# A change to a kernel

A Trainium2 kernel in raw Bass. Each change is traced through the code before it is run; then its result is given, and at the end why.

## The inputs

From the reference program:

~~~python
D_MODEL = 1024
BATCH = 1
SEQ = 256
DEPTH = 1
N_META = 16
D_MIX = D_MODEL
D_HYENA = D_MIX // 2
D_HGRN = D_MIX - D_HYENA
HYENA_ORDER = 2
SHORT_CONV = 3
FILTER_EMB = 33
FILTER_BANDS = (FILTER_EMB - 1) // 2
FILTER_HIDDEN = 64
DECAY_TARGET = 1e-2
FAST_DECAY_PCT = 0.3
SLOW_DECAY_PCT = 1.5
HGRN_HEAD_DIM = 128
HGRN_HEADS = D_HGRN // HGRN_HEAD_DIM
CHUNK = 64
N_GROUPS = 8
EXPERTS_PER_GROUP = 8
N_EXPERTS = N_GROUPS * EXPERTS_PER_GROUP
TOP_K = 2
D_EXPERT = D_MODEL // 2
MOE_BLOCK = 128
D_HYENA_PROJ = (HYENA_ORDER + 1) * D_HYENA
D_HGRN_PROJ = 5 * D_HGRN
D_IN_PROJ = D_HYENA_PROJ + D_HGRN_PROJ
EPS = 1e-6
DEPTH_2 = 2
N_MEM = 256
N_BRANCH = 5
BRANCH_WIDTH = D_MODEL // 2
N_HEADS = 4
HEAD_DIM = BRANCH_WIDTH // N_HEADS
SB_BLOCK = 128
GMLP_BLOCK = 128
GM_GROUPS = 4
CONV_WIDTH = 4
ROPE_BASE = 10000.0
_first_inputs = second_inputs
_narrow_inputs = second_inputs
_drawn_inputs = setup_inputs
def setup_inputs(seed=0):
    out = dict(first_inputs(seed))
    for name, value in second_inputs(seed + 1).items():
        if name != "x":
            out[name + "_2"] = value
    return out
def setup_inputs(seed=0):
    import zlib
    import numpy as np
    out = dict(_drawn_inputs(seed))
    spreads = {}
    factors = {'lb_bwd': 4.615,
     'b_fgate_2': 26.088,
     'hgrn_norm': 3.975,
     'filt_freq': 3.375,
     'hyena_norm': 2.772,
     'norm_ffn': 3.011}
    for name, (base, spread) in spreads.items():
        noise = np.random.default_rng([zlib.crc32(name.encode()), seed]).standard_normal(out[name].shape)
        drawn = base * np.exp(spread * noise) if base else spread * noise
        out[name] = jnp.asarray(drawn.astype(out[name].dtype))
    for name, factor in factors.items():
        out[name] = (out[name] * factor).astype(out[name].dtype)
    return out
~~~

## The kernel

This version passes the check below. Parts that the changes do not touch are left out, as marked.

~~~python
import math
from contextlib import ExitStack
import numpy as np
import concourse.bass as bass
from concourse import mybir
F32 = mybir.dt.float32
I32 = mybir.dt.int32
ALU = mybir.AluOpType
ACT = mybir.ActivationFunctionType
AX = mybir.AxisListType.X
P = 128
D = 1024
# ... lines 13 to 61 left out
HEAD_SUMS = ((4, 0), (4, 1), (2, 1), (6, 0))
# ... lines 63 to 71 left out
OUT_BANK = (2, 1, 0, 5, 0, 1, 0, 1)
# ... lines 73 to 92 left out
def shape_constants():
# ... lines 94 to 96 left out
    c.add("ones", np.ones((P, P)))
# ... lines 98 to 118 left out
    earlier = np.zeros((P, SEQ))
# ... lines 120 to 221 left out
def norm_sum(pe, ones, squares, n, out, done):
    for k in range(n):
        last = pe.matmul(out, ones, squares[:, k, :], start=(k == 0), stop=(k == n - 1))
# ... lines 225 to 228 left out
def build_program(nc, d, spot):
    with ExitStack() as ctx:
# ... lines 231 to 240 left out
        ps = ctx.enter_context(nc.psum_tensor("ps", [P, 8, 512], F32))
        lay = Layout(arena)
        n_const = sum(w for _, w in spot["shape"].values())
        const = lay.take(n_const)
        param1 = lay.take(sum(w for _, w in spot["first"].values()))
# ... lines 246 to 249 left out
        w_param2 = sum(w for _, w in spot["layer"].values())
# ... lines 251 to 259 left out
        ident, ones, eps = C("ident"), C("ones"), C("eps")
# ... lines 261 to 286 left out
        class Plan:
            def __init__(self, l, unit_base, job_base):
# ... lines 289 to 300 left out
                for _ in range(2):
# ... lines 302 to 330 left out
        n_lc = sum(w for _, w in spot["late"].values())
# ... lines 332 to 391 left out
        x_sum = [la.take(4, P) for _ in range(4)]
# ... lines 393 to 395 left out
        y_sum = [la.take(2, P) for _ in range(4)]
        u11, u21, u22 = (la.take(HALF) for _ in range(3))
# ... lines 398 to 403 left out
        def P2(l, name, i=0, rows=P, row=0):
            at, w = spot["layer"][name]
            return param2[row:row + rows, l * w_param2 + at + i:l * w_param2 + at + i + 1]
        def LC(name):
            at, w = spot["late"][name]
            return late[:, at:at + w]
        def job_done(eng, j):
            eng.wait_ge(sem("job"), j + 1)
        def evacuated(eng, j):
            if j >= 0:
                eng.wait_ge(sem(f"job_out{j % 2}"), j // 2 + 1)
        w3_in = [nc.alloc_semaphore(f"w3_in{i}") for i in range(6)]
        def bank_of(name, j):
            return (4 if name == "gm_v" else 0) + j % 2
        def unit_evacuated(eng, plan, name):
            last = 1 if name in ON_TOKENS else 3
            if plan.step[name] == 1:
                evacuated(eng, plan.job(name, last - 1))
            evacuated(eng, plan.job(name, last))
        def unit_slot(u):
            key = unit_key[u]
            return ring[:, SLOT2[key], :] if key < RING2 else ring[:, key, :] if key < RING - 1 else early[:, :]
        def layer_unit(sp, u):
            sp.dma_start(unit_slot(u), d["w_layers"][u]).then_inc(w3_in[unit_key[u]], 16)
        def unit_loaded(eng, u):
            eng.wait_ge(w3_in[unit_key[u]], 16 * unit_nth[u])
        def gate_blocks(plan, b):
            lo, hi = (unit_slot(plan.merge_unit + 3 * b + i).rearrange("p (k n) -> p k n", n=D) for i in range(2))
            return lo[:, :, 0:HALF], lo[:, :, HALF:D], hi[:, :, 0:HALF], hi[:, :, HALF:D]
        def up_blocks(plan, b):
            t = unit_slot(plan.merge_unit + 3 * b + 2).rearrange("p (k n) -> p k n", n=D)
            return t[:, 0:2, 0:HALF], t[:, 0:2, HALF:D], t[:, 2:4, 0:HALF], t[:, 2:4, HALF:D]
        def quarters(x):
            n = x.shape[1] // 2
            return x[:, 0:n, 0:P], x[:, n:2 * n, 0:P], x[:, 0:n, P:SEQ], x[:, n:2 * n, P:SEQ]
        branch_y = {4: ("xa_y", NH), 0: ("sb_y", NH), 1: ("ml_y", 1), 3: ("rt_y", 1), 2: ("gm_y", 1)}
        def layers_sync(sp):
            for plan in plans:
                l, names = plan.l, plan.merge_unit - plan.unit_base
                def used(gates, ups=0):
                    if gates > 0:
                        sp.wait_ge(sem("gate_prod"), 7 * NBR * l + gates)
                    if ups > 0:
                        sp.wait_ge(sem("up_prod"), 7 * NBR * l + ups)
                for i in range(names):
                    if l == 0 and i < RING2:
                        continue
                    if i >= RING2:
                        job_done(sp, plan.job_ends[i - RING2] - 1)
                    elif i == 0:
                        sp.wait_ge(sem("gate_prod"), 7 * NBR * l - 2)
                    else:
                        sp.wait_ge(sem("up_prod"), 7 * NBR * l)
                    layer_unit(sp, plan.unit_base + i)
                    if i == 8:
                        if l:
                            sp.wait_ge(sem("gate_prod"), 7 * NBR * l)
                        layer_unit(sp, plan.merge_unit + 1)
                job_done(sp, plan.job_ends[names - 3] - 1)
                layer_unit(sp, plan.merge_unit)
                job_done(sp, plan.job_ends[names - 2] - 1)
                layer_unit(sp, plan.merge_unit + 2)
                job_done(sp, plan.job_ends[names - 1] - 1)
                layer_unit(sp, plan.merge_unit + 5)
                sp.wait_ge(sem("rt_h"), NH * (l + 1))
                layer_unit(sp, plan.merge_unit + 4)
                sp.wait_ge(sem("rt_y"), l + 1)
                layer_unit(sp, plan.merge_unit + 3)
                for b in range(2, NBR):
                    used(7 * (b - 2) + 5)
                    layer_unit(sp, plan.merge_unit + 3 * b)
                    used(7 * (b - 1), 7 * (b - 1))
                    layer_unit(sp, plan.merge_unit + 3 * b + 1)
                    layer_unit(sp, plan.merge_unit + 3 * b + 2)
                used(7 * (NBR - 2) + 5)
                layer_unit(sp, plan.out_unit)
                used(7 * (NBR - 1))
                layer_unit(sp, plan.out_unit + 1)
            out = d["out"].rearrange("(k p) t -> p k t", p=P)
            for k in range(0, KD, 2):
# ... lines 484 to 489 stand in the diff
                def w(name, per, k):
                    pe.wait_ge(sem(name), l * per + k)
                def unit_in(u):
                    unit_loaded(pe, u)
                def strip(name, s, lhs=an):
                    u = plan.unit_at[name]
                    if s == 0:
                        unit_in(u)
                    t = unit_slot(u).rearrange("p (s k m) -> p s k m", s=4, k=KD)
                    j = job(name, s)
                    evacuated(pe, j - 2)
                    for k in range(KD):
                        if (name, s) == ("sb_q", 0):
                            w("pre_n", KD, k + 1)
                        last = pe.matmul(ps[:, j % 2, 0:SEQ], t[:, s, k, :], lhs[:, k, :], start=(k == 0), stop=(k == KD - 1))
                    last.then_inc(sem("job"), 1)
                def on_tokens(name, m, lhs=an):
                    u = plan.unit_at[name]
                    if m == 0:
                        unit_in(u)
                    t = unit_slot(u).rearrange("p (s k m) -> p s k m", s=4, k=KD)
                    j = job(name, m)
                    if name != "sb_v":
                        evacuated(pe, j - 2)
                    for k in range(KD):
                        last = pe.matmul(ps[:, bank_of(name, j), :], lhs[:, k, m * P:(m + 1) * P], t[:, :, k, :], start=(k == 0), stop=(k == KD - 1))
                    last.then_inc(sem("job"), 1)
# ... lines 517 to 522 stand in the diff
                    w("x_gain", KD, k + 1)
                    for m in range(2):
                        last = pe.matmul(ps[:, bank_of("gm_v", m), :], x_gain[:, k, m * P:(m + 1) * P], t[:, :, k, :], start=(k == 0), stop=(k == KD - 1))
                        if k == KD - 1:
                            last.then_inc(sem("job"), 1)
                w("pre_sum", 1, 1)
                last = pe.matmul(ps[:, 3, 0:SEQ], ones, an[:, 0, :], start=True, stop=True)
                if l == 0:
                    last = pe.matmul(ps[:, 3, SEQ:2 * SEQ], ones, post_sq[:, 0, :], start=True, stop=True)
                last.then_inc(sem("ss_pre"), 1)
                on_tokens("sb_v", 0, x_gain)
                w("pre_r", 1, 1)
                for m in range(2):
                    last = pe.matmul(ps[:, 2, m:m + 1], rstd[0:1, m * P:(m + 1) * P], ones[0:1, 0:1], start=True, stop=True)
                last.then_inc(sem("col_ps"), 1)
                on_tokens("sb_v", 1, x_gain)
                project("sb_q")
                project("sb_k")
                def causal_pair(out, lhs, rhs):
                    pe.matmul(out[:, 0:SEQ], lhs(0), rhs[:, 0:SEQ], start=True, stop=True)
                    return pe.matmul(out[:, SEQ:3 * P], lhs(1), rhs[:, P:SEQ], start=True, stop=True)
                def causal_sum(out, lhs, weights):
                    pe.matmul(out, lhs(0), weights[:, 0:SEQ], start=True, stop=False, skip_group_check=True)
                    return pe.matmul(out[:, P:SEQ], lhs(1), weights[:, SEQ:3 * P], start=False, stop=True, skip_group_check=True)
                def sb_logits(hd):
                    if hd >= 2:
                        w("sb_zc", NH, hd - 1)
                    causal_pair(ps[:, 2 + hd % 2, :], lambda kt: sb_k[:, hd, kt * P:(kt + 1) * P], sb_q[:, hd, :]).then_inc(sem("sz_ps"), 1)
                unit_evacuated(pe, plan, "sb_k")
                w("pre_col", 1, 1)
                sb_logits(0)
                w("gm_n", 1, 1)
                for g in range(4):
                    for nb in range(2):
                        last = pe.matmul(ps[:, 6 + g // 2, (g % 2) * SEQ + nb * P:(g % 2) * SEQ + (nb + 1) * P], gm_v[:, nb, g * P:(g + 1) * P],
                                         gm_ws[:, g, :], start=True, stop=True)
                last.then_inc(sem("gm_ps"), 1)
                unit_evacuated(pe, plan, "sb_v")
                w("gm_mix", 4, 4)
                for hd in range(NH):
                    if hd + 1 < NH:
                        sb_logits(hd + 1)
                    strip("sb_z", hd)
                    w("sb_sp", NH, hd + 1)
                    bank = ps[:, 4 + hd % 2, :]
                    pe.matmul(bank[:, 0:3 * P], C("notbefore"), sb_sp, start=True, stop=False, skip_group_check=True)
                    pe.matmul(bank[:, P:SEQ], ones, sb_sp[:, SEQ:3 * P], start=False, stop=True, skip_group_check=True).then_inc(sem("sr_ps"), 1)
                    strip("xa_q", hd)
                    w("sb_e", NH, hd + 1)
                    if hd >= 2:
                        w("sb_y", NH, hd - 1)
                    causal_sum(ps[:, 6 + hd % 2, 0:SEQ], lambda kt: sb_v[:, kt, hd * P:(hd + 1) * P], sb_w).then_inc(sem("so_ps"), 1)
                mk, mv = (mem_k1, mem_v1) if l else (mem_k0, mem_v0)
                def xa_logits(hd):
                    if hd >= 2:
                        w("xa_e", 2 * NH, 2 * hd - 2)
                    for st in range(2):
                        last = pe.matmul(ps[:, 2 + hd % 2, st * SEQ:(st + 1) * SEQ], xa_q[:, hd, st * P:(st + 1) * P], mk[:, hd, :], start=True, stop=True)
                    last.then_inc(sem("xl_ps"), 1)
                unit_evacuated(pe, plan, "xa_q")
                w("sb_y", NH, NH)
                xa_logits(0)
                project("xa_z")
                for hd in range(NH):
                    if hd + 1 < NH:
                        xa_logits(hd + 1)
                    strip("ml_q", hd)
                    w("xa_p", NH, hd + 1)
                    if hd >= 2:
                        w("xa_t", NH, hd - 1)
                    for st in range(2):
                        for mt in range(2):
                            last = pe.transpose(ps[:, 4 + hd % 2, mt * SEQ + st * P:mt * SEQ + (st + 1) * P],
                                                xa_l[:, hd % 2, st, mt * P:(mt + 1) * P], ident)
                    last.then_inc(sem("xt_ps"), 1)
                    strip("ml_k", hd)
                    w("xa_t", NH, hd + 1)
                    if hd >= 2:
                        w("xa_y", NH, hd - 1)
                    for mt in range(2):
# ... lines 603 to 632 left out
                for hd in range(NH):
# ... lines 634 to 640 left out
                    causal_sum(ps[:, 4 + hd % 2, SEQ:2 * SEQ], lambda kt: ones, ml_w[:, hd % 2, :]).then_inc(sem("mo_ps"), 1)
# ... lines 642 to 672 left out
                def product(bank, lhs, rhs, first, done):
                    n = lhs.shape[1]
                    for k in range(n):
                        last = pe.matmul(ps[:, bank, :], lhs[:, k, :], rhs[:, k, :], start=(first and k == 0), stop=(k == n - 1), skip_group_check=True)
                    last.then_inc(sem(done), 1)
                def turn(tt, half, bank):
                    for c in range(4):
                        at = half * HALF + c * P
                        last = pe.transpose(ps[:, bank, c * P:(c + 1) * P], merged[:, tt, at:at + P], ident)
# ... lines 682 to 753 left out
                def out_rows(i, rows):
                    t = unit_slot(plan.out_unit + i // 4).rearrange("p (s k m) -> p s k m", s=4, k=KD)
                    bank, first, ends = OUT_BANK[i], rows[0] in (0, 4) and (i >= 4 or rows[0] == 4), rows[-1] == KD - 1 if i >= 4 else rows[-1] == 3
                    for k in rows:
                        last = pe.matmul(ps[:, bank, 0:SEQ], t[:, i % 4, k, :], turned[:, k, :], start=(first and k == rows[0]),
# ... lines 759 to 779 left out
                pe.matmul(ps[:, 2, 0:SEQ], ones, post_sq[:, 0, :], start=True, stop=False)
                w("post_sq", KD, KD)
                pe.matmul(ps[:, 2, 0:SEQ], ones, post_sq[:, KD - 1, :], start=False, stop=True).then_inc(sem("ss_post"), 1)
        def layers_act(act):
# ... lines 784 to 786 left out
            for plan in plans:
# ... lines 788 to 838 left out
                def sb_softplus(hd):
# ... lines 840 to 846 left out
                    act.activation(sb_sp, sb_sp, ACT.Ln, bias=ones[:, 0:1]).then_inc(sem("sb_ln"), 1)
# ... lines 848 to 877 left out
                link(act.activation(wide_flat, wide_flat, ACT.Ln, bias=ones[:, 0:1]))
# ... lines 879 to 882 left out
                act.activation(ml_g[0:4, 2, :], ml_g[0:4, 2, :], ACT.Ln, bias=ones[0:4, 0:1]).then_inc(sem("mg_l"), 1)
# ... lines 884 to 935 left out
                def sigmoid(b, i, tile):
                    w("gate_m", Q, 4 * b + i + 1)
                    link(act.activation(tile, tile, ACT.Ln, bias=ones[:, 0:1]))
                    act.activation(tile, tile, ACT.Exp, scale=-1.0).then_inc(sem("gate_r"), 1)
                def turn(i, tt, half, bank):
                    w("turn_ps", 4, i + 1)
                    act.copy(turned[:, 4 * half:4 * half + 4, tt * P:(tt + 1) * P], ps[:, bank, :].rearrange("p (c t) -> p c t", t=P)).then_inc(sem("turned"), 1)
# ... lines 943 to 987 left out
        def layers_dve(dve):
            vc = Chain(dve, sem("dve_layer_chain"))
            link, tick = vc.link, vc.tick
            link(dve.tensor_scalar(mean_of, ones, 1.0 / P, None, ALU.mult))
            for plan in plans:
# ... lines 993 to 1225 left out
                def add_product(b, i, tile, bank, product, copied, done):
                    w(product, G, 7 * b + (2, 4, 7)[i])
                    w(copied, U, 3 * b + (1, 3, 2)[i])
                    dve.tensor_tensor(tile, ps[:, bank, :], tile, ALU.add).then_inc(sem(done), 1)
# ... lines 1230 to 1319 left out
        vt = [m1.take(HALF) for _ in range(NCH - 1)]
# ... lines 1321 to 1333 left out
        f_rel, f_cum, f_q, f_kk = (m5.take(2, T) for _ in range(4))
# ... lines 1335 to 1387 left out
        def _(sp):
# ... lines 1389 to 1481 left out
        def _(pe):
# ... lines 1483 to 1535 left out
            for o in range(2):
                bank = [spectrum_bank(o, i) for i in range(5)]
                for i in range(4):
                    if o == 1 and i >= 1:
                        pe.wait_ge(sem("odd_part"), 1) if i == 2 else pe.wait_ge(sem("spectrum"), 2 if i == 1 else 4)
                    pe.matmul(ps[:, bank[i], :], basis[:, i, :], filt[:, i % 2, 2 * (i // 2) + o, :], start=True, stop=False)
                for i in range(4):
                    last = pe.matmul(ps[:, bank[i], :], tail_basis[32 * i:32 * i + 32, :], filt[32 * i:32 * i + 32, 2, 2 * (i // 2) + o, :],
# ... lines 1544 to 1547 left out
                for tt in range(3):
                    rows = P if tt < 2 else 32
                    for i, sine in enumerate((0, 1, 1, 0)):
                        last = pe.matmul(ps[32 * i:32 * i + 32, bank[4], :], rest_basis[0:rows, sine, tt, :],
# ... lines 1552 to 1612 left out
            def head_sum(hd):
                bank, half = HEAD_SUMS[hd]
                pe.wait_ge(sem("sq_head"), hd + 1)
                pe.matmul(ps[:, bank, half * SEQ:(half + 1) * SEQ], ones, head_sq[:, hd, :], start=True, stop=True).then_inc(sem("ss_head"), 1)
# ... lines 1617 to 1624 left out
            for it in range(2 * NH):
# ... lines 1626 to 1646 left out
                if it == 2 * NH - 1:
                    pe.wait_ge(sem("sq_hy"), 1)
                    norm_sum(pe, ones, hyena_sq, 4, ps[:, 2, 0:SEQ], sem("ss_hy"))
# ... lines 1650 to 1699 left out
            def token_squares():
                pe.wait_ge(sem("sum_ffn"), 1)
                pe.wait_ge(sem("sq_ffn"), KD)
                for i, squares in enumerate((token_sq, out_sq[:, KD - 1, :])):
                    for tt in range(2):
                        last = pe.matmul(ps[:, 7, tt:tt + 1], squares[:, tt * P:(tt + 1) * P], ones[:, 0:1],
                                         start=(i == 0 and tt == 0), stop=(i == 1), skip_group_check=True)
                last.then_inc(sem("ss_ffn"), 1)
            def tokens_turned():
                for n, bank in enumerate((3, 6, 4, 5)):
                    tt, half = n % 2, n // 2
                    for c in range(4):
                        last = pe.transpose(ps[:, bank, c * P:(c + 1) * P], an[:, 4 * half + c, tt * P:(tt + 1) * P], ident)
                    last.then_inc(sem("xn_ps"), 1)
            pe.wait_ge(sem("sum_mem"), 1)
            pe.matmul(ps[:, 7, 0:SEQ], ones, mem_sq[0][:, 0, :], start=True, stop=True).then_inc(sem("ss_mem"), 1)
# ... lines 1716 to 1745 left out
            pe.matmul(ps[:, 7, NE:2 * NE], ones, chosen[:, 0, :], start=True, stop=False)
            pe.matmul(ps[:, 7, NE:2 * NE], C("before"), chosen[:, 1, :], start=False, stop=True)
            pe.matmul(ps[:, 7, 2 * NE:3 * NE], ones, chosen[:, 0, :], start=True, stop=False)
            pe.matmul(ps[:, 7, 2 * NE:3 * NE], ones, chosen[:, 1, :], start=False, stop=True).then_inc(sem("slots_ps"), 1)
# ... lines 1750 to 1755 left out
                last.then_inc(sem("scatter_ps"), 1)
            def expert_weights(it, v, first, tail):
                s = FIRST_SLOT.get(v) if first else (v + 2) % RING
                if tail and v in (9, 11):
                    pe.wait_ge(sem("tail9" if v == 9 else "tail11_0"), 16)
                elif not first:
                    pe.wait_ge(sem(f"w2_in{s // 2 * 2}"), it * 32 + (v // RING + 1) * 16)
                elif v == 3:
                    pe.wait_ge(sem("spot_in"), 16)
                    return spot_w
                elif v == 11:
                    pe.wait_ge(sem("early_in"), 16)
                    pe.sem_inc(sem("w2_in0"), 16)
                    return early[:, :]
                else:
                    pe.wait_ge(sem(f"w2_in{s}"), 32 if v >= 7 else 16)
                return ring[:, s, :]
            def expert_group(it, mem_job=None, tail=False):
                if mem_job == 0:
                    pe.wait_ge(sem("xn"), 4)
                    pe.wait_ge(sem("first_hot"), 1)
                else:
                    pe.wait_ge(sem("onehot"), it + 1)
                    pe.wait_ge(sem("scattered"), 4 * it)
                for k in range(KD):
                    for tt in range(2):
                        last = pe.matmul(ps[:, 4 + k // 4, (k % 4) * P:(k % 4 + 1) * P], xn[:, tt, k * P:(k + 1) * P],
                                         onehot[:, tt, :], start=(tt == 0), stop=(tt == 1))
                last.then_inc(sem("gather_ps"), 1)
                if mem_job == 0:
                    pe.wait_ge(sem("onehot"), 1)
                for tt in range(2):
                    last = pe.transpose(ps[:, 7, tt * P:(tt + 1) * P], weighted[:, tt, :], ident)
                last.then_inc(sem("back_ps"), 1)
                for v in range(8):
                    if v in (0, 2):
                        pe.wait_ge(sem("xg"), 2 * it + 1 + v // 2)
                    w = expert_weights(it, v, mem_job == 0, tail).rearrange("p (k e n) -> p k e n", k=2, n=FE)
                    for k in range(2):
                        for e in range(GRP):
                            last = pe.matmul(ps[CAP * e:CAP * (e + 1), v // 4, :], xg[:, (v % 4) * 2 + k, CAP * e:CAP * (e + 1)],
                                             w[:, k, e, :], start=(v % 4 == 0 and k == 0), stop=(v % 4 == 3 and k == 1))
                    last.then_inc(sem("unit_free"), 1)
                    if v == 3 and mem_job == 0:
                        pe.sem_inc(sem("mem_ps"), 1)
                    elif v == 3 and mem_job is not None:
                        l, n = mem_job // (NH + 2), mem_job % (NH + 2)
                        pe.wait_ge(sem(f"in_mem_w{n // NH}"), 16 * (l + 1))
                        pe.wait_ge(sem(f"mem_t{l}"), KD)
                        tokens = an if l else mem_t0
                        t = mem_w[n // NH].rearrange("p (s k m) -> p s k m", s=4, k=KD)
                        for k in range(KD):
                            if n < NH:
                                last = pe.matmul(ps[:, 6, 0:SEQ], t[:, n, k, :], tokens[:, k, :], start=(k == 0), stop=(k == KD - 1))
                            else:
                                m = n - NH
                                last = pe.matmul(ps[:, 6, :], tokens[:, k, m * P:(m + 1) * P], t[:, :, k, :], start=(k == 0), stop=(k == KD - 1))
                        last.then_inc(sem("mem_ps"), 1)
                pe.wait_ge(sem("mid"), it + 1)
                if mem_job is not None:
                    pe.wait_ge(sem("mem_kv"), mem_job + 1)
                for c in range(FE // P):
                    last = pe.transpose(ps[:, 6, c * P:(c + 1) * P], mid[:, c * P:(c + 1) * P], ident)
                last.then_inc(sem("mid_ps"), 1)
                pe.wait_ge(sem("mid_t"), it + 1)
                for v in range(8, 12):
                    if v > 8:
                        scatter(it, v - 9)
                    w = expert_weights(it, v, mem_job == 0, tail).rearrange("p (c e n) -> p c e n", c=4, n=SEQ)
                    q = v - 8
                    for c in range(4):
                        if tail and v == 11 and c == 2:
                            pe.wait_ge(sem("tail11_1"), 16)
                        for e in range(GRP):
                            last = pe.matmul(ps[CAP * e:CAP * (e + 1), 2 + q % 2, 0:SEQ], mid_t[:, c, CAP * e:CAP * (e + 1)],
                                             w[:, c, e, :], start=(c == 0), stop=(c == 3))
                    last.then_inc(sem("unit_free"), 1)
                scatter(it, 3)
            for it in range(PEELED):
                expert_group(it, it)
            pe.wait_ge(sem("rounds"), 1)
            more_rounds = pe.value_load(rounds[0:1, 0:1], min_val=0, max_val=SEQ // CAP - 1)
# ... lines 1838 to 1843 stand in the diff
            act.preload_act_table_set(LN_EXP)
            for k in range(KD):
                if k % 4 == 0:
                    act.wait_ge(sem(f"in_h{k // 4}"), 16)
                act.activation(a[:, k, :], h[:, k, :], ACT.Square).then_inc(sem("squares"), 1)
            act.wait_ge(sem("ss_mix"), 1)
            norm_rstd(act, ac, rstd, ps[:, 3, 0:T], D, eps_early, sem("rstd_mix"))
            act.wait_ge(sem("hid_arg"), 1)
            act.activation(hid, hid, ACT.Sin).then_inc(sem("hid_act"), 1)
            def log_forget(it):
                hd, bwd, b = it // 2, it % 2, it % 2
                act.activation(f_rel[:, b, :], hg[:, 4 + 4 * bwd + hd, :], ACT.Ln, bias=lb[:, bwd, 0, hd:hd + 1],
                               scale=lb[:, bwd, 1, hd:hd + 1]).then_inc(sem("log_f"), 1)
            def scan_exp(it):
                b = it % 2
                act.wait_ge(sem("cum"), it + 1)
                act.activation(f_q[:, b, :], f_rel[:, b, :], ACT.Exp).then_inc(sem("scan_exp"), 1)
                act.activation(f_kk[:, b, :], f_rel[:, b, :], ACT.Exp, scale=-1.0).then_inc(sem("scan_exp"), 1)
                act.activation(decay[:, b, :], decay[:, b, :], ACT.Exp).then_inc(sem("scan_exp"), 1)
            def conv_stage(n):
                o, part = n // 8, n % 8 - 1
                if part in (0, 1):
                    act.wait_ge(sem("uf_ps"), 3 * o + part + 1)
                    if o:
                        act.wait_ge(sem("conv_ps"), 4)
                    act.copy(uf[:, 1, part, :], ps[:, FOLD_BANK[part][1], :]).then_inc(sem("odd_in"), 1)
            act.wait_ge(sem("hid_arg"), 2)
            act.activation(hid, hid, ACT.Sin).then_inc(sem("hid_act"), 1)
            act.wait_ge(sem("in_const"), 16)
            for n in range(RAW, WOVEN + 1):
                j = strip_of(n)
                if n == 20:
                    act.wait_ge(sem("strip_out0"), 7)
                    log_forget(0)
                if n == 21:
                    scan_exp(0)
                if n == LEAD:
                    for o in range(2):
                        act.wait_ge(sem("spectrum_ps"), 2 * o + 1)
                        for part in range(2):
                            act.copy(spectra[:, 1, 2 * o + part, :], ps[:, spectrum_bank(o, 2 * part + 1), :]).then_inc(sem("odd_part"), 1)
                        act.wait_ge(sem("spectrum_ps"), 2 * o + 2)
                        act.copy(spectra[:, 2, 2 * o, :], ps[:, spectrum_bank(o, 4), :]).then_inc(sem("spectrum_rest"), 1)
                    act.wait_ge(sem("rope_arg"), 2)
                    act.activation(xr(rope), xr(rope), ACT.Sin).then_inc(sem("rope"), 1)
                    act.preload_act_table_set(LN_EXP)
                    act.wait_ge(sem("lb_diff"), 1)
                    act.activation(lb[:, :, 0, :], lb[:, :, 0, :], ACT.Exp).then_inc(sem("lb_exp"), 1)
                act.wait_ge(sem("strip"), n + 1)
                if n == WOVEN:
                    act.wait_ge(sem("convolved"), 5)
                    act.copy(padded[:, j % 4, 1:T + 1], ps[:, 3, 0:T]).then_inc(sem("late_out"), 1)
                elif j < HY:
                    act.wait_ge(sem("convolved"), j - 3)
                    act.copy(padded[:, j % 4, 1:T + 1], strip_at(n)).then_inc(sem(f"strip_out{n % 2}"), 1)
                elif 24 <= j < 28:
                    act.copy(hg[:, j - HY, :], strip_at(n)).then_inc(sem(f"strip_out{n % 2}"), 1)
                else:
                    act.activation(sig[:, n % 2, :], strip_at(n), ACT.Exp, scale=-1.0).then_inc(sem("strip_exp"), 1)
                if n >= LEAD and n % 2:
                    conv_stage((n - LEAD) // 2)
            for c in range(NCH):
                act.wait_ge(sem("vt_ps"), c + 1)
                act.copy(vt[c][0:CHH, :], ps[0:CHH, VT_BANK[c], :]).then_inc(sem("vt"), 1)
            def head_squares(hd):
                act.wait_ge(sem("head"), hd + 1)
                act.activation(head_sq[:, hd, :], hg[:, 4 + hd, META:T], ACT.Square).then_inc(sem("sq_head"), 1)
            def head_rstd(hd):
                act.wait_ge(sem("ss_head"), hd + 1)
                bank, half = HEAD_SUMS[hd]
                norm_rstd(act, ac, head_sq[:, hd, :], ps[:, bank, half * SEQ:(half + 1) * SEQ], P, eps, sem("rstd_head"))
            def between(it, i):
                kind, n = BETWEEN[2 * it + i]
                if kind == "conv":
                    conv_stage(n)
                if kind != "strip":
                    return
                j = strip_of(n)
                act.wait_ge(sem("strip"), n + 1)
                if j < HY:
# ... lines 1924 to 1979 left out
            for n, bank in enumerate((3, 6, 4, 5)):
                tt, half = n % 2, n // 2
                act.wait_ge(sem("xn_ps"), n + 1)
                act.activation(xn[:, tt, half * 512:(half + 1) * 512], ps[:, bank, :], ACT.Copy, scale=tok_col[:, tt:tt + 1]).then_inc(sem("xn"), 1)
# ... lines 1984 to 2010 left out
        def _(dve):
# ... lines 2012 to 2392 left out
                        dve.wait_ge(sem("scatter_ps"), it * 4 + q + 1)
                        dve.tensor_tensor(x_tok[:, 2 * q:2 * q + 2, :], x_tok[:, 2 * q:2 * q + 2, :], ps[:, 4 + q, :].rearrange("p (k t) -> p k t", k=2),
                                          ALU.add).then_inc(sem("scattered"), 1)
# ... lines 2396 to 2401 left out
                    dve.wait_ge(sem("scattered"), it * 4 + 4)
# ... lines 2403 to 2409 left out
        with nc.Block() as block:
            @block.sync
            def _(sp):
                layers_sync(sp)
            @block.tensor
            def _(pe):
                layers_pe(pe)
            @block.scalar
            def _(act):
                layers_act(act)
            @block.vector
            def _(dve):
# ... lines 2422 to 2502 left out
~~~

## The check

Each version is built for the chip and then run in the instruction-level simulator with its race detector on. The run must end, and the outputs must be finite and agree with the reference within bounds. A version can fail by a data race, a semaphore race, a deadlock, NaN or inf, wrong values, a read of memory that it has not written, or a refusal by the build. The simulator fills memory that was never written with NaN and refuses most reads of bytes that still belong to an earlier tile. The race detector takes semaphore waits and drains, with what follows from them, as order. Queue order serves between TensorE's matmuls and transposes, except in the row-tile case below; on another engine it does not order a compute instruction's write after an earlier compute instruction's read, whatever the distance. It also counts as data races, when nothing orders them, two engines on one PSUM bank and 32-partition quadrant, reads included; two matmuls from different row tiles of one tiling mode into one bank and quadrant; and two Pool instructions in which different Q7 cores both read or both write the same 16 partitions, the cores being counted from each operand's start partition. A wait on an engine's compute instruction covers its earlier compute instructions. Most reads of SBUF or PSUM bytes last written under another tensor's name are refused, padding included.

## Change 1, to the kernel above

~~~diff
--- before.py
+++ after.py
@@ -484,6 +484,9 @@
                 sp.wait_ge(sem("x_out"), ((LAYERS - 1) * KD + k) // 2 + 1)
                 sp.dma_start(out[:, k:k + 2, :], x_tok[:, k:k + 2, :]).then_inc(sem("out"), 16)
             sp.wait_ge(sem("out"), 16 * KD // 2)
+        def hold_clock(pe, n):
+            for _ in range(n):
+                pe.matmul(ps[:, 7, 0:P], ones, ones, start=True, stop=True)
         def layers_pe(pe):
             for plan in plans:
                 l, job = plan.l, plan.job
@@ -517,6 +520,7 @@
                 def project(name, lhs=an):
                     for i in range(2 if name in ON_TOKENS else 4):
                         (on_tokens if name in ON_TOKENS else strip)(name, i, lhs)
+                hold_clock(pe, 12 if l else 6)
                 unit_in(plan.unit_at["gm_v"])
                 t = unit_slot(plan.unit_at["gm_v"]).rearrange("p (s k m) -> p s k m", s=4, k=KD)
                 for k in range(KD):
@@ -1838,6 +1842,7 @@
             with pe.Fori(PEELED, more_rounds * NGRP + NGRP - 1) as it:
                 expert_group(it)
             expert_group(pe.snap(more_rounds * NGRP + NGRP - 1), tail=True)
+            hold_clock(pe, 4)
         @block.scalar
         def _(act):
             ac = Chain(act, sem("act_chain"))
~~~

### Trace

1. The hunks in order.
 - Hunk 1 adds `hold_clock(pe, n)`: n TensorE matmuls of `ones` by `ones` into `ps[:, 7, 0:P]`, each `start=True, stop=True`. It has no wait and no increment.
 - Hunk 2 calls it at the head of each layer's projections, 12 times when l = 1 and 6 times when l = 0, before the `gm_v` unit is awaited.
 - Hunk 3 calls it 4 times on the TensorE queue of the expert block, after `expert_group(..., tail=True)`.
 - No semaphore count, tag or buffer changes. The touched memory is PSUM bank 7, all 128 partitions, columns 0 to 127, and `ones` as a read.

2. Is the new matmul legal? `c.add("ones", np.ones((P, P)))` gives a 128 x 128 operand. The output is 128 fp32 columns, 512 of the bank's 2048 bytes, with both operands in SBUF and the output in PSUM. The existing `pe.matmul(ps[:, 3, 0:SEQ], ones, ...)` in the layers and `pe.matmul(ps[:, 7, 0:SEQ], ones, mem_sq[0]...)` in the expert part show `ones` live in both places. It is constant data loaded long before either call, so no unwritten read arises.

3. Hunk 2, l = 0: are bank 7's values needed when the 6 matmuls run? The layer's own first printed use of bank 7 is `ps[:, 6 + g // 2, ...]` under `w("gm_n", 1, 1)`, with `start=True`, later in the same TensorE queue. TensorE against TensorE is served by queue order, and the full-array matmuls share one row tile. `layers_pe` runs under a separate `with nc.Block() as block:`. How the two blocks are joined is not printed, so no conflict follows from these lines.

4. Hunk 2, l = 1: the previous layer's bank 7 users include `gm_ps` (g = 2, 3) and `so_ps` (hd = 1, 3). The `so_ps` readers are covered by `w("sb_y", NH, NH)`, which TensorE passes in layer 0. `OUT_BANK = (2, 1, 0, 5, 0, 1, 0, 1)` leaves bank 7 alone, and `ss_post` uses bank 2. The banks of `product` and `turn` in the merge stand in left-out lines, so whether a reader of bank 7 could still be running there stays undecided.

5. Hunk 3: what is the last thing TensorE does before the 4 matmuls? `expert_group` ends with `scatter(it, 3)`. The body of `scatter` is partly left out, but it ends in `last.then_inc(sem("scatter_ps"), 1)`. Its consumer is printed:
 `dve.wait_ge(sem("scatter_ps"), it * 4 + q + 1)` and then `dve.tensor_tensor(x_tok[:, 2 * q:2 * q + 2, :], ..., ps[:, 4 + q, :]..., ALU.add).then_inc(sem("scattered"), 1)`.
 By hand: q = 0 reads bank 4, q = 1 bank 5, q = 2 bank 6 and q = 3 bank 7, all 512 columns of it.

6. Does something hold TensorE between that scatter and the new write? With it = the last group, VectorE starts its bank 7 read once `scatter_ps` reaches 4 * it + 4, a count that the final scatter matmul supplies. On the TensorE queue the next instructions are the four `hold_clock` matmuls, and none carries a wait on `scattered`. The ordinary path is guarded differently: inside a later group `pe.wait_ge(sem("scattered"), 4 * it)` comes before the next gather and the bank 7 transposes. After the tail no group follows, so that guard is absent.

7. What follows? The matmuls write columns 0 to 127 of bank 7 while VectorE is waiting to read, or reading, those same bytes. The Trainium skill's PSUM page says that two engines on one bank and quadrant at once raise a collision that hardware does not arbitrate, and that ordering must come from semaphores. Here VectorE's read comes after the scatter but is unordered against the new matmuls. The values could also change: each dummy output is 128.0, which would replace the expert sums of tokens 0 to 127 in chunk k = 6 of `x_tok`. The race detector reports the unordered pair first.

8. Could the tail take its last sums elsewhere? The printed add is indexed by `it` and q with no bank variant, and `dve.wait_ge(sem("scattered"), it * 4 + 4)` expects all four adds. The lines enclosing that add are left out; the printed lines give bank 7 for q = 3.

9. Weighing: operand legality and layer 0's own later uses give no fault, and layer 1 is undecided on unseen merge lines. The tail call overwrites bank 7 directly after the scatter that VectorE still has to read, on every schedule without an ordering wait. The forecast is a data race on PSUM bank 7, met before any comparison of wrong values.

Verdict before the run: it fails with a data race (chance of passing: 4 in 100).

### Result

The version failed with a data race.

~~~text
PsumBankConflict: PSUM bank conflict (core 0): DVE READ(ps) and the earlier PE WRITE(ps) both use PSUM bank 7, partitions 0-31, and nothing orders them: the earlier instruction is PE instruction #3345 and engine DVE is only synchronized with PE instructions through #3341.
Prior Instruction I-3963 :  PE Matmult out=[dt.float32@ps_set+3584:[[4096, 128], [1, 128]]] in=[dt.float32@arena_set+128:[[28300, 128], [1, 128]], dt.float32@arena_set+128:[[28300, 128], [1, 128]]] start_tensor_calc=True stop_tensor_calc=True tile_size=(128, 128) tile_position=(0, 0) 
Current Instruction I-5286 : DVE TensorTensor wait:S[scatter_ps]>=R[DVE_tmp_5249] out=[dt.float32@arena_set+3398:[[28300, 128], [272, 2], [1, 256]]] in=[dt.float32@arena_set+3398:[[28300, 128], [272, 2], [1, 256]], dt.float32@ps_set+3584:[[4096, 128], [1, 512]]] op=AluOpType.add  update:S[scattered]++1
~~~

## Trying a fix

Step 6 found it: PE #3345 is the fourth hold_clock matmul, and DVE is ordered only through #3341, likely the final scatter matmul, when I-5286 reads bank 7. A repair must put the last scattered increment before those writes; waiting keeps all four matmuls.

~~~diff
--- before.py
+++ after.py
@@ -1842,5 +1842,7 @@
             with pe.Fori(PEELED, more_rounds * NGRP + NGRP - 1) as it:
                 expert_group(it)
-            expert_group(pe.snap(more_rounds * NGRP + NGRP - 1), tail=True)
+            last_group = pe.snap(more_rounds * NGRP + NGRP - 1)
+            expert_group(last_group, tail=True)
+            pe.wait_ge(sem("scattered"), 4 * last_group + 4)
             hold_clock(pe, 4)
         @block.scalar
~~~

Group it waits for 4 * it earlier adds, so 4 * last_group + 4 counts the tail's four as well, and the bank 7 read precedes the dummy writes. The adds need only scatters already queued, so no deadlock cycle appears. The remaining risk is layer 1's call: merge readers of bank 7 likely finish before the output projection that TensorE has already run, but those lines are left out. Chance of passing: 88 in 100.

The patched version passed the check.

The run confirms that a wait for the tail's adds removes the race; it was not run on a chip. It cures the fault and gives up the overlap of the four matmuls with those adds. "A repair must put the last scattered increment before those writes" is too strong: a bank with no pending reader would also do. Naming #3341, clearing layer 1's merge readers and saying that the adds need only scatters already queued rested on left-out lines; hunk 2 had no run alone.

## Why change 1 failed

The deciding rule is that two engines on one PSUM bank and quadrant need an order between them, whichever columns they touch. The Trainium skill's PSUM page makes it a real hazard: hardware does not arbitrate a TensorE write against a VectorE read, so an overlap on a chip would raise a collision error, and the read would mostly return wrong data (not run). Without overlap, the dummies could still replace unread sums. Before the change, no printed TensorE instruction followed the tail in that block.

The trace in hindsight. The forecast was right. Steps 5 to 7 decided it, and they hold: q = 3 reads bank 7, no wait on `scattered` stands before the dummies, and the group guard has no later group to act in. Step 2's "loaded long before either call" rested on left-out lines, and step 3 left the joining of the blocks open because it is not printed. Step 4 left the layer 1 reuse of bank 7 undecided; the patched version keeps `hold_clock(pe, 12 if l else 6)` on bank 7 and passes, so the check finds no fault in either layer. Step 8's doubt about another bank is settled by the message's `ps_set+3584`.

To carry over. When filler matmuls are added behind a kernel's last group, list the readers still due on the chosen PSUM bank and find the wait on the TensorE queue that covers them; a guard at the head of the next group protects nothing after the last one.
